# Recurrent layer: reordering of projections, gates and scans, with gate results parked in spare slots and stacked LRU operands moved by DMA

A Trainium2 kernel in Tile, reviewed for correctness before it was run.

## The reference

~~~python
import math
import jax, jax.numpy as jnp
from jax import lax
import numpy as np
D_MODEL = 1024
BATCH = 1
SEQ = 512
DEPTH = 2
CHUNK = 64
N_META = 16
N_A_LAYERS = DEPTH // 2
N_B_LAYERS = DEPTH - N_A_LAYERS
D_RNN = 3 * D_MODEL // 2
N_LRU_BLOCKS = 16
LRU_BLOCK = D_RNN // N_LRU_BLOCKS
LRU_C = 8.0
CONV_A_WIDTH = 4
N_FOX_HEADS = 16
FOX_HEAD_DIM = D_MODEL // N_FOX_HEADS
Q_BLOCK = 128
D_FF = ((8 * D_MODEL // 3 + 255) // 256) * 256
CONV_F_WIDTH = 3
DN_ALPHA = (2 * DEPTH) ** 0.25
DN_BETA = (8 * DEPTH) ** -0.25
LN_EPS = 1e-5
kernel_name = "yoco_rglru_fox_convffn_deepnorm"
def layer_norm(x, g, b):
    xf = x.astype(jnp.float32)
    mu = jnp.mean(xf, axis=-1, keepdims=True)
    var = jnp.mean(jnp.square(xf - mu), axis=-1, keepdims=True)
    y = (xf - mu) * lax.rsqrt(var + LN_EPS)
    return (y * g.astype(jnp.float32) + b.astype(jnp.float32)).astype(x.dtype)
def causal_dwconv(x, w, b):
    width = w.shape[0]
    length = x.shape[1]
    xp = jnp.pad(x, ((0, 0), (width - 1, 0), (0, 0)))
    y = b
    for k in range(width):
        y = y + xp[:, k:k + length] * w[k]
    return y
def rg_lru(x, w_r, b_r, w_i, b_i, lam):
    bsz, length, width = x.shape
    xb = x.reshape(bsz, length, N_LRU_BLOCKS, LRU_BLOCK)
    r = jax.nn.sigmoid(jnp.einsum('blnc,ncd->blnd', xb, w_r).reshape(bsz, length, width) + b_r)
    i = jax.nn.sigmoid(jnp.einsum('blnc,ncd->blnd', xb, w_i).reshape(bsz, length, width) + b_i)
    log_a = -LRU_C * r.astype(jnp.float32) * jax.nn.softplus(-lam.astype(jnp.float32))
    a = jnp.exp(log_a)
    u = jnp.sqrt(-jnp.expm1(2.0 * log_a)) * (i * x).astype(jnp.float32)
    def combine(left, right):
        a1, b1 = left
        a2, b2 = right
        return a1 * a2, a2 * b1 + b2
    _, h = lax.associative_scan(combine, (a, u), axis=1)
    return h.astype(x.dtype)
def recurrent_mixer(x, w_in, conv_w, conv_b, w_r, b_r, w_i, b_i, lam, w_out):
    gr = x @ w_in
    gate, rec = gr[..., :D_RNN], gr[..., D_RNN:]
    rec = causal_dwconv(rec, conv_w, conv_b)
    h = rg_lru(rec, w_r, b_r, w_i, b_i, lam)
    return (jax.nn.gelu(gate) * h) @ w_out
def conv_ffn(x, w_in, conv_w, conv_b, w_out):
    h = causal_dwconv(x @ w_in, conv_w, conv_b)
    gate, val = h[..., :D_FF], h[..., D_FF:]
    return (jax.nn.gelu(gate) * val) @ w_out
def to_heads_padded(t, lp):
    bsz, length, _ = t.shape
    t = t.reshape(bsz, length, N_FOX_HEADS, FOX_HEAD_DIM).transpose(0, 2, 1, 3)
    return jnp.pad(t, ((0, 0), (0, 0), (0, lp - length), (0, 0)))
def shared_kv(x, kv_w, f_b):
    length = x.shape[1]
    lp = -(-length // Q_BLOCK) * Q_BLOCK
    z = x @ kv_w
    k = to_heads_padded(z[..., :D_MODEL], lp)
    v = to_heads_padded(z[..., D_MODEL:2 * D_MODEL], lp)
    log_f = jax.nn.log_sigmoid(z[..., 2 * D_MODEL:].astype(jnp.float32) + f_b.astype(jnp.float32))
    c = jnp.cumsum(log_f, axis=1).transpose(0, 2, 1)
    c = jnp.pad(c, ((0, 0), (0, 0), (0, lp - length)), mode='edge')
    return k, v, c
def forgetting_attention(q, k, v, c):
    lp = q.shape[2]
    scale = q.shape[-1] ** -0.5
    outs = []
    for q0 in range(0, lp, Q_BLOCK):
        end = q0 + Q_BLOCK
        s = jnp.einsum('bhqd,bhkd->bhqk', q[:, :, q0:end], k[:, :, :end]).astype(jnp.float32) * scale
        s = s + c[:, :, q0:end, None] - c[:, :, None, :end]
        mask = jnp.arange(end)[None, :] <= jnp.arange(q0, end)[:, None]
        s = jnp.where(mask, s, -jnp.inf)
        p = jax.nn.softmax(s, axis=-1).astype(v.dtype)
        outs.append(jnp.einsum('bhqk,bhkd->bhqd', p, v[:, :, :end]))
    return jnp.concatenate(outs, axis=2)
def fox_mixer(x, w_in, w_out, k, v, c):
    bsz, length, _ = x.shape
    qg = x @ w_in
    q = to_heads_padded(qg[..., :D_MODEL], k.shape[2])
    o = forgetting_attention(q, k, v, c)[:, :, :length]
    o = o.transpose(0, 2, 1, 3).reshape(bsz, length, D_MODEL)
    return (o * jax.nn.sigmoid(qg[..., D_MODEL:])) @ w_out
def setup_inputs(seed: int = 0) -> dict:
    key = jax.random.key(seed)
    ks = jax.random.split(key, 24)
    f32 = jnp.float32
    d = D_MODEL
    def nrm(k, shape, scale):
        return jax.random.normal(k, shape, f32) * scale
    u = jax.random.uniform(ks[9], (N_A_LAYERS, D_RNN), f32, 0.9, 0.999)
    a0 = u ** (1.0 / LRU_C)
    lam = jnp.log(a0) - jnp.log1p(-a0)
    kv_w = jnp.concatenate([
        nrm(ks[11], (d, d), d ** -0.5),
        nrm(ks[12], (d, d), d ** -0.5 * DN_BETA),
        nrm(ks[13], (d, N_FOX_HEADS), d ** -0.5),
    ], axis=1)
    return {
        "x": nrm(ks[0], (BATCH, SEQ, d), 1.0),
        "meta": nrm(ks[1], (N_META, d), 1.0),
        "a_w_in": nrm(ks[2], (N_A_LAYERS, d, 2 * D_RNN), d ** -0.5),
        "a_conv_w": nrm(ks[3], (N_A_LAYERS, CONV_A_WIDTH, D_RNN), CONV_A_WIDTH ** -0.5),
        "a_conv_b": nrm(ks[4], (N_A_LAYERS, D_RNN), 0.02),
        "a_w_r": nrm(ks[5], (N_A_LAYERS, N_LRU_BLOCKS, LRU_BLOCK, LRU_BLOCK), LRU_BLOCK ** -0.5),
        "a_b_r": nrm(ks[6], (N_A_LAYERS, D_RNN), 0.02),
        "a_w_i": nrm(ks[7], (N_A_LAYERS, N_LRU_BLOCKS, LRU_BLOCK, LRU_BLOCK), LRU_BLOCK ** -0.5),
        "a_b_i": nrm(ks[8], (N_A_LAYERS, D_RNN), 0.02),
        "a_lambda": lam,
        "a_w_out": nrm(ks[10], (N_A_LAYERS, D_RNN, d), D_RNN ** -0.5 * DN_BETA),
        "kv_w": kv_w,
        "kv_f_b": jax.random.uniform(ks[14], (N_FOX_HEADS,), f32, 1.0, 4.0),
        "b_w_in": nrm(ks[15], (N_B_LAYERS, d, 2 * d), d ** -0.5),
        "b_w_out": nrm(ks[16], (N_B_LAYERS, d, d), d ** -0.5 * DN_BETA),
        "f_w_in": nrm(ks[17], (DEPTH, d, 2 * D_FF), d ** -0.5),
        "f_conv_w": nrm(ks[18], (DEPTH, CONV_F_WIDTH, 2 * D_FF), CONV_F_WIDTH ** -0.5),
        "f_conv_b": nrm(ks[19], (DEPTH, 2 * D_FF), 0.02),
        "f_w_out": nrm(ks[20], (DEPTH, D_FF, d), D_FF ** -0.5 * DN_BETA),
        "ln1_g": 1.0 + nrm(ks[21], (DEPTH, d), 0.02),
        "ln1_b": nrm(ks[22], (DEPTH, d), 0.02),
        "ln2_g": 1.0 + nrm(ks[23], (DEPTH, d), 0.02),
        "ln2_b": nrm(jax.random.fold_in(key, 99), (DEPTH, d), 0.02),
    }
def reference(x, meta, a_w_in, a_conv_w, a_conv_b, a_w_r, a_b_r, a_w_i, a_b_i, a_lambda, a_w_out,
              kv_w, kv_f_b, b_w_in, b_w_out, f_w_in, f_conv_w, f_conv_b, f_w_out,
              ln1_g, ln1_b, ln2_g, ln2_b):
    bsz = x.shape[0]
    h = jnp.concatenate([jnp.broadcast_to(meta.astype(x.dtype), (bsz, N_META, D_MODEL)), x], axis=1)
    k = v = c = None
    for layer in range(DEPTH):
        if layer < N_A_LAYERS:
            mix = recurrent_mixer(h, a_w_in[layer], a_conv_w[layer], a_conv_b[layer],
                                  a_w_r[layer], a_b_r[layer], a_w_i[layer], a_b_i[layer],
                                  a_lambda[layer], a_w_out[layer])
        else:
            if layer == N_A_LAYERS:
                k, v, c = shared_kv(h, kv_w, kv_f_b)
            j = layer - N_A_LAYERS
            mix = fox_mixer(h, b_w_in[j], b_w_out[j], k, v, c)
        h = layer_norm(DN_ALPHA * h + mix, ln1_g[layer], ln1_b[layer])
        ffn = conv_ffn(h, f_w_in[layer], f_conv_w[layer], f_conv_b[layer], f_w_out[layer])
        h = layer_norm(DN_ALPHA * h + ffn, ln2_g[layer], ln2_b[layer])
    return h[:, N_META:]
_drawn_inputs = setup_inputs
def setup_inputs(seed=0):
    import zlib
    import numpy as np
    out = dict(_drawn_inputs(seed))
    spreads = {}
    factors = {'a_b_r': 64.0,
     'a_b_i': 58.895,
     'kv_f_b': 166.704,
     'f_conv_b': 6.282,
     'kv_w': 3.006,
     'b_w_in': 4.486,
     'b_w_out': 3.584}
    for name, (base, spread) in spreads.items():
        noise = np.random.default_rng([zlib.crc32(name.encode()), seed]).standard_normal(out[name].shape)
        drawn = base * np.exp(spread * noise) if base else spread * noise
        out[name] = __import__('jax').numpy.asarray(drawn.astype(out[name].dtype))
    for name, factor in factors.items():
        out[name] = (out[name] * factor).astype(out[name].dtype)
    return out
~~~

## The kernel before

This version passed the check below.

Parts that the change does not touch are left out, as marked.

~~~python
import math
from contextlib import ExitStack
import concourse.bass as bass
import concourse.tile as tile
from concourse import mybir
from concourse._compat import with_exitstack
F32 = mybir.dt.float32
F32R = mybir.dt.float32r
AF = mybir.ActivationFunctionType
ALU = mybir.AluOpType
AX = mybir.AxisListType
D, SEQ, META = 1024, 512, 16
T = SEQ + META
RNN, FF, HEADS, HD = 1536, 2816, 16, 64
KD, KR, KF = D // 128, RNN // 128, FF // 128
ALPHA = 4.0 ** 0.25
EPS = 1e-5
PAD = 4
SLOT = PAD + T
NG, NL = 45, 3
AHEAD, EARLY, URGENT = 50, 200, 200
BEFORE = "g0 g0 g1 g1"
SUMMED = "p1 p1"
STARTED = "v1 p1 p1"
PLAN = [
    "- v1 v1 v1", "v1 p2 p2 p2", "g2 p2 g2 -", "p3 p3 p3 p3", "- g3 g3 p4", "p4 g4 p4 p4", "v2 v2 v2 v2", "v2 g4 p5 p5",
    "p5 p5 g5 g5", "p6 p6 p6 p6", "v3 v3 v3 v3+p7", "v3 g6 p7 p7", "p7 - g6 g7", "g7 e e e", "e e e e", "- e e e"]
LRU_W = 960
LRU_AT = {"00": 0, "11": 128, "22": 256, "2": 384, "1": 416, "mid": 544, "12": 672, "10": 704, "mid lo": 832}
ORDER = "R3 R4 R5 S0 L0 R6 S1 R7 R8 L1 R9 S2 R10 R11 L2 G0 S3 G1 L3 G2 F0 F1 F2 G3 F3 " \
    "G4 F4 G5 F5 G6 F6 G7 G8 G9 F7 F8 F9 G10 F10 G11 F11"
P_ACW, P_ACB, P_BR, P_BI, P_LAM = 0, 48, 60, 72, 84
P_FC = 96
P_LN = P_FC + 2 * 4 * 44
NPRM = P_LN + 2 * 4 * 8
class Slot:
    def __init__(self, ap):
        self.f, self.r = ap.bitcast(F32), ap.bitcast(F32R)
class Memory:
    def __init__(self, pool, n, name):
        self.pool, self.idle, self.count, self.name = pool, list(range(n)), 0, name
    def take(self, dtype):
        p = Place()
        p.owner, p.i = self, self.idle.pop(0)
        self.count += 1
        p.ap = self.pool.tile([128, 2 * SLOT], dtype, tag=f"{self.name}{p.i}", bufs=1, name=f"{self.name}_{self.count}")
        p.slots = [Slot(p.ap[:, :SLOT]), Slot(p.ap[:, SLOT:])]
        return p
class Place:
    def __getitem__(self, j):
        return self.slots[j]
    def free(self):
        self.owner.idle.append(self.i)
@with_exitstack
def trunk(ctx: ExitStack, tc: tile.TileContext, d, out):
    nc = tc.nc
    const = ctx.enter_context(tc.tile_pool(name="const", bufs=1))
    psum = ctx.enter_context(tc.tile_pool(name="psum", bufs=1, space=bass.MemoryType.PSUM))
    mem, loads = Memory(const, NG, "g"), Memory(const, NL, "l")
    turn, reserved = [0], set()
    def fresh_bank(i):
        return psum.tile([128, 512], F32, tag=f"b{i}", bufs=1, name="bank")
    def bank():
        while turn[0] % 8 in reserved:
            turn[0] += 1
        turn[0] += 1
        return fresh_bank((turn[0] - 1) % 8)
    prm = const.tile([128, NPRM], F32, name="prm")
    cst = const.tile([128, 272], F32, name="cst")
    small = const.tile([128, 176], F32, name="small")
    ones = const.tile([128, 128], F32, name="ones")
    fb = const.tile([128, HEADS], F32, name="fb")
    ident, tri = cst[:, 0:128], cst[:, 128:256]
    eps = small[:, 36:37]
    def col(i):
        return prm[:, i:i + 1]
    line, late = [None], [None]
    def kept(x, engine):
# ... lines 79 to 83 left out
    def stt(o, a, s, b, op0, op1):
        return kept(nc.vector.scalar_tensor_tensor(o, in0=a, scalar=s, in1=b, op0=op0, op1=op1), "v")
    def act(o, i, f, order=None, **k):
        x = nc.scalar.activation(o, i, f, **k)
        if order:
            tc.stamp_issue_order_token(x.ins, order)
            return x
        return kept(x, "a")
# ... lines 92 to 98 left out
    class Weights:
        def __init__(self, ap, per=8, width=128, pool=None, pool_step=1, soon=AHEAD):
            self.ap, self.per, self.width, self.pool, self.pool_step, self.soon = ap, per, width, pool, pool_step, soon
            self.live = {}
        def lows(self, n):
            by_pool = self.pool is not None and n >= self.pool and (n - self.pool) % self.pool_step == 0
            return nc.gpsimd if by_pool else nc.vector
        def get(self, i, engine=None):
            n = i // self.per
            if n not in self.live:
                w = self.per * self.width
                raw, hi, lo = loads.take(F32), mem.take(F32R), mem.take(F32R)
                with tc.high_priority(EARLY):
                    nc.sync.dma_start(raw.ap[:, :w], self.ap[n])
                with tc.high_priority(self.soon):
                    line[0] = late[0]
                    kept(nc.scalar.copy(hi.ap[:, :w], raw.ap[:, :w]), "a")
                    tt(engine or self.lows(n), lo.ap[:, :w], raw.ap[:, :w], hi.ap[:, :w].bitcast(F32), ALU.subtract)
                    line[0] = None
                raw.free()
                self.live[n] = hi, lo
            hi, lo = self.live[n]
            s = slice((i % self.per) * self.width, (i % self.per + 1) * self.width)
            return hi.ap[:, s], lo.ap[:, s]
        def ahead(self, n):
            for i in range(n):
                self.get(i * self.per)
        def drop(self, upto):
            for n in sorted(self.live):
                if (n + 1) * self.per <= upto:
                    for p in self.live.pop(n):
                        p.free()
    def mm(ps, w, x, first, last):
        nc.tensor.matmul(ps, lhsT=w, rhs=x, start=first, stop=last)
    def turned(ps, x):
        nc.tensor.transpose(ps, x, ident[:x.shape[0], :x.shape[0]])
    def project(ps, W, base, xs, cols, n=None, k0=0, between={}):
        n = n or len(xs)
        for k, x in enumerate(xs, k0):
            if k in between:
                between[k]()
            wh, wl = W.get(base + k)
            xh, xl = x[0].r[:, cols], x[1].r[:, cols]
            mm(ps, wh, xh, k == 0, False)
            mm(ps, wh, xl, False, False)
            mm(ps, wl, xh, False, k == n - 1)
    def project_all(units, xs, between={}):
        n = len(xs)
        for k, x in enumerate(xs):
            if k in between:
                between[k]()
            for ps, W, base, cols in units:
                project(ps, W, base, [x], cols, n, k)
    def split(p, src, cols, rows=slice(0, 128), func=AF.Copy, **k):
        act(p[0].r[rows, cols], src, AF.Copy)
        tt(nc.vector, p[1].r[rows, cols], src, p[0].f[rows, cols], ALU.subtract)
    def split_half(p, src, cols):
        act(p[0].r[:, cols], src, AF.Copy, scale=0.5)
        stt(p[1].r[:, cols], src, 0.5, p[0].f[:, cols], ALU.mult, ALU.subtract)
    def tok(a, n):
        return slice(PAD + a, PAD + a + n)
    A = slice(PAD, SLOT)
    nc.vector.memset(ones, 1.0 / D)
    nc.vector.memset(eps, EPS)
    act(small[:, 37:38], eps, AF.Sigmoid)
    warm = fresh_bank(7)
    for _ in range(11):
        nc.tensor.matmul(warm[:, 0:128], lhsT=ones, rhs=ones, start=True, stop=True)
    xs, x32 = [], [mem.take(F32) for _ in range(KD // 2)]
    W_rec0, W_rec = Weights(d["w_rec0"], per=3, pool=4), Weights(d["w_rec"], pool=1, pool_step=2)
    for k in range(KD):
        p = mem.take(F32R)
        for s in (p[0], p[1]):
            nc.gpsimd.memset(s.f[:, :PAD], 0.0)
        xs.append(p)
    for k in range(KD):
        w = x32[k // 2][k % 2].f[:, A]
        with tc.high_priority(EARLY):
            nc.sync.dma_start(w, d["x"][k])
        W_rec0.get(3 * k)
        with tc.high_priority(AHEAD):
            split(xs[k], w, A)
        if k == 3:
            nc.sync.dma_start(prm, d["prm"])
    def log1p_series(o, e, t1, t2):
        nc.vector.tensor_scalar(t1, e, 2.0, None, op0=ALU.add)
        nc.vector.reciprocal(t2, t1)
        tt(nc.vector, t1, e, t2, ALU.mult)
        tt(nc.vector, t2, t1, t1, ALU.mult)
        nc.vector.tensor_scalar(o, t2, 1.0 / 15.0, None, op0=ALU.mult)
        for n in (13, 11, 9, 7, 5, 3):
            stt(o, o, 1.0 / n, t2, ALU.add, ALU.mult)
        stt(o, o, 1.0, t1, ALU.add, ALU.mult)
        nc.vector.tensor_scalar(o, o, 2.0, None, op0=ALU.mult)
    m8, p4 = small[:, 0:12], small[:, 12:24]
    def decay_rates():
        lam = prm[:, P_LAM:P_LAM + KR]
        w0, w1, w2, w3 = (small[:, 40 + 12 * i:52 + 12 * i] for i in range(4))
        act(w0, lam, AF.Abs)
        act(w0, w0, AF.Exp, scale=-1.0)
        log1p_series(w3, w0, w1, w2)
        nc.vector.tensor_scalar(w1, lam, -1.0, 0.0, op0=ALU.mult, op1=ALU.max)
        tt(nc.vector, w1, w1, w3, ALU.add)
        nc.vector.tensor_scalar(m8, w1, -8.0, None, op0=ALU.mult)
        nc.vector.tensor_scalar(p4, w1, 4.0, None, op0=ALU.mult)
        nc.sync.dma_start(cst, d["cst"])
        nc.sync.dma_start(fb, d["fb"])
    class Norm:
        open = rest = None
        short = False
        def __init__(self, old, old32, halves, layer, which, tail, keep=True):
            self.old, self.old32, self.halves, self.tail, self.keep = old, old32, halves, tail, keep
            self.base = P_LN + (layer * 4 + which * 2) * 8
            self.rp, self.banks, self.script = None, {}, "fff|fm|f|f|f|fsss|fsss|fsssssssss".split("|")
        def r(self, m, c):
            return self.rp[m // 2][m % 2].f[:, c]
        def add(self, m, h, ps, first, final):
            t0, n = self.halves[h]
            c = tok(t0, n)
            if self.rp is None:
                self.rp = self.old32 or [mem.take(F32) for _ in range(KD // 2)]
            r = self.r(m, c)
            early = KD - self.tail
            if final and m >= early:
                in_line(self.late)(m, h, c, ps[:, :n])
                return
            if first and self.old32:
                stt(r, self.old32[m // 2][m % 2].f[:, c], ALPHA, ps[:, :n], ALU.mult, ALU.add)
            elif first:
                hi, lo = self.old[m].slots
                stt(r, lo.f[:, c], ALPHA, ps[:, :n], ALU.mult, ALU.add)
                stt(r, hi.f[:, c], ALPHA, r, ALU.mult, ALU.add)
            else:
                tt(nc.vector, r, r, ps[:, :n], ALU.add)
            if not final:
                return
            if m == 0 and h == 0:
                self.S, self.Q, self.X = mem.take(F32), mem.take(F32), mem.take(F32)
            S, s = self.S[0].f[:, c], self.S[1].f[:, c]
            if m == 1:
                tt(nc.gpsimd, S, self.r(0, c), r, ALU.add)
            elif 1 < m < early:
                tt(nc.vector if m == early - 1 else nc.gpsimd, S, S, r, ALU.add)
        def begin_all(self, m):
            if self.rp is None:
                self.rp = [mem.take(F32) for _ in range(KD // 2)]
            for t0, n in self.halves:
                c = tok(t0, n)
                r = self.r(m, c)
                hi, lo = self.old[m].slots
                nc.gpsimd.tensor_tensor(r, hi.f[:, c], lo.f[:, c], op=ALU.add)
                nc.gpsimd.tensor_scalar(r, r, ALPHA, 0.0, op0=ALU.mult, op1=ALU.add)
        def sum(self, m, h, ps):
            t0, n = self.halves[h]
# ... lines 253 to 262 left out
        def centred(self, h, first=False):
            whole = self.short and h == 1
            t0, n = self.halves[h]
            c = tok(t0, n)
# ... lines 267 to 269 left out
            def begin():
                mean = bank()[:, :n]
                mm(mean, ones, S, True, True)
                act(s, mean, AF.Copy, scale=KD / early)
                stt(S, s, -float(early), S, ALU.mult, ALU.add)
            @in_line
            def one(k):
                r = self.r(k, c)
                if k < early or not first:
                    tt(nc.vector, r, r, s, ALU.subtract)
                elif self.old32:
                    stt(r, self.old32[k // 2][k % 2].f[:, c], ALPHA, s, ALU.mult, ALU.subtract)
                else:
                    hi, lo = self.old[k].slots
                    stt(r, lo.f[:, c], ALPHA, s, ALU.mult, ALU.subtract)
                    stt(r, hi.f[:, c], ALPHA, r, ALU.mult, ALU.add)
                if k < early or whole:
# ... lines 287 to 295 left out
        def square(self, m, h, c, whole=False):
            r, q = self.r(m, c), self.Q[0].f[:, c]
            e = nc.vector if m >= KD - self.tail and not whole else nc.gpsimd
            if m == 0:
                act(q, r, AF.Square)
# ... lines 301 to 309 left out
        def its_bank(self, i, h):
            if h == 0 and i not in self.banks:
                b = bank()
                self.banks[i] = (turn[0] - 1) % 8
                return b
            return fresh_bank(self.banks[i])
        @in_line
        def measure(self, h):
            t0 = self.halves[h][0]
            w, at = self.places(h)
            B = len(at)
# ... lines 321 to 328 left out
            tt(nc.vector, v, sh, sh, ALU.mult)
            tt(nc.vector, v, ps[:w, 4:4 + B], v, ALU.subtract)
            act(v, v, AF.Sqrt, bias=eps[:w])
            self.v = v
# ... lines 333 to 338 left out
        def begin(self, h):
# ... lines 340 to 348 left out
            s = self.S[1].f[:, c]
            act(s, self.shift[:, :n], AF.Copy)
            act(self.Q[0].f[:, c], self.rstd[:, :n], AF.Copy)
            for m in range(KD):
                r = self.r(m, c)
                if m < 3:
                    tt(nc.vector, r, r, self.shift[:, :n], ALU.subtract)
                else:
                    tt(nc.gpsimd, r, r, s, ALU.subtract)
        def chunk(self, h, m, new):
            t0, n = self.halves[h]
# ... lines 360 to 365 left out
            self.lows()
            self.open = p[1].r[:, c], r, b, p[0].f[:, c], ALU.add, ALU.subtract
        def lows(self):
            if self.open:
# ... lines 370 to 391 left out
    class LastNorm(Norm):
# ... lines 393 to 403 left out
        def measure(self, h, parts=None):
            t0, n = self.halves[h]
            w, at = self.places(h)
            B = len(at)
# ... lines 408 to 411 left out
            tt(nc.vector, v, sh, sh, ALU.mult)
            tt(nc.vector, v, self.stat[1][:w, 0:B], v, ALU.subtract)
            act(v, v, AF.Sqrt, bias=eps[:w])
            act(self.S[1].f[:, tok(t0, n)], self.shift[:, :n], AF.Copy)
            self.v = v
        def begin(self, h):
# ... lines 418 to 424 left out
            for m in range(KD):
                r = self.r(m, c)
                if m < 3:
                    tt(nc.vector, r, r, self.shift[:, :n], ALU.subtract)
                else:
                    tt(nc.gpsimd, r, r, self.S[1].f[:, c], ALU.subtract)
        def chunk(self, h, m, new):
            t0, n = self.halves[h]
# ... lines 433 to 436 left out
            act(r, r, AF.Identity, bias=col(self.base + 8 + m))
            if h == 1 and m >= 6:
                nc.sync.dma_start(out[m][:, o], r)
            elif m % 2:
                pair = self.rp[m // 2].ap.rearrange("p (s x) -> p s x", s=2)
                nc.sync.dma_start(out[m - 1:m + 1].rearrange("s p x -> p s x")[:, :, o], pair[:, :, c])
    def out_products(W, base, ins, norm, m, h, held={}, between={}, get=bank):
        K = len(ins)
# ... lines 445 to 448 left out
        else:
            ps, k = get(), 0
        project(ps[:, :n], W, base + m * K, ins[k:], tok(t0, n), K, k, between)
        if h == 1:
            W.drop(base + (m + 1) * K)
        return ps
    def out_unit(W, base, ins, norm, m, h, first, final, held={}, between={}, get=bank):
        norm.add(m, h, out_products(W, base, ins, norm, m, h, held, between, get), first, final)
    def out_hold(W, base, ins, K, norm, m, h):
        t0, w = norm.halves[h]
        ps = bank()
        reserved.add((turn[0] - 1) % 8)
        project(ps[:, :w], W, base + m * K, ins, tok(t0, w), K)
        return ps, len(ins), (turn[0] - 1) % 8
    def out_last(W, base, ins, norm, first, following, held={}):
        cut = KD - norm.tail
# ... lines 465 to 470 left out
        K = len(ins)
        for m in range(cut, KD):
            with tc.high_priority(URGENT):
                out_unit(W, base, ins, norm, m, 0, first, True, held)
            if m == cut:
# ... lines 476 to 482 left out
        for m in range(cut, KD):
            with tc.high_priority(URGENT):
                out_unit(W, base, ins, norm, m, 1, first, True, {}, hooks.get(m, {}))
                if m > cut and m < KD - 1:
                    step(1)
        for p in ins + (norm.old if first and not norm.old32 else []):
            p.free()
        return new
    def out_short(parts, norm, following, held):
        cut, norm.short = KD - norm.tail, True
        def ahead(i):
            late[0] = "norm"
            following.get(i * KD, nc.gpsimd if i == 3 else nc.vector)
            late[0] = None
        for m in range(cut):
            for h in range(2):
                out_unit(*parts[m], norm, m, h, False, True, held)
        waiting = {}
        with tc.high_priority(URGENT):
            for m in range(cut, KD):
                waiting[m] = out_products(*parts[m], norm, m, 0, held)
# ... lines 504 to 513 left out
        for m in range(cut, KD):
            with tc.high_priority(URGENT):
                W, base, ins = parts[m]
                ps = out_products(W, base, ins, norm, m, 1, {}, hooks if m == KD - 1 else {})
                in_line(norm.sum)(m, 1, ps)
            for i in early.get(m, ()):
                ahead(i)
        reserved.clear()
        turn[0] = 4
        norm.rest = norm.centred(1)
        norm.script = "cfcfcfcc|c|f|f|fcfc|c|fmsfsf|fssssssss".split("|")
        for p in parts[KD - 1][2]:
            p.free()
        return norm.new
    def out_end(W, base, ins, norm, held):
        cut = KD - norm.tail
        last = KD - 1
        norm.steps = [norm.spread(i, None) for i in range(2)]
        with tc.high_priority(URGENT):
            for h in range(2):
                for m in range(KD):
                    between = {}
                    if h and m == last:
                        between[len(ins) - 1] = lambda: norm.sums(1, (norm.S[0], norm.Q[0]), True, False)
                    ps = out_products(W, base, ins, norm, m, h, held, between)
                    if m == cut:
                        norm.center(h, False)
                    if h and m == last:
                        in_line(norm.sum)(m, h, ps)
                    else:
                        norm.add(m, h, ps, False, True)
                    if h and m == 0:
                        norm.measure(0)
                    elif h:
                        next(norm.steps[0], None)
                        next(norm.steps[0], None)
            x = (norm.X[0], norm.X[1], norm.Q[1])[last % 3]
            c = tok(*norm.halves[1])
            in_line(act)(x.f[:, c], norm.r(last, c), AF.Square)
            norm.measure(1, (norm.rp[last // 2][last % 2], x))
            for _ in norm.steps[1]:
                pass
    def rest(norm):
        first, second = norm.steps
        moves = {"f": lambda: next(first, None), "s": lambda: next(second, None),
                 "m": lambda: norm.measure(1), "c": lambda: next(norm.rest, None)}
        def before(k):
            late[0] = "norm"
            with tc.high_priority(URGENT):
                for move in norm.script[k]:
                    moves[move]()
        return {k: lambda k=k: before(k) for k in range(KD)}
    HALVES = [(0, 272), (272, 256)]
    NEED = [(14, 258), (272, 256)]
    used = {}
    def gbank(first, n):
        used[first] = used.get(first, -1) + 1
        return fresh_bank(first + used[first] % n)
    W_lru, W_gate = Weights(d["w_lru"], per=1, width=LRU_W, pool=0), Weights(d["w_gate"], soon=20)
    xc, ax, stacks = [], [], {}
    def stack(g):
        x0, x1, x2 = xc[3 * g:3 * g + 3]
        p, e = mem.take(F32R), mem.take(F32R)
        first, second, ends = p[0], p[1], e[0]
        f0, f1, f2 = (ax[3 * g + i][1].f for i in range(3))
        stacks[g] = p, e
        def high(o, to, x, of):
            nc.gpsimd.tensor_scalar(o.r[to, A], x[of, A], 1.0, 0.0, op0=ALU.mult, op1=ALU.add)
        def low(o, to, p, x, of):
            tt(nc.vector, o.r[to, A], x[of, A], p[0].f[of, A], ALU.subtract)
        r = [slice(32 * i, 32 * i + 32) for i in range(4)]
        top, bottom = slice(0, 64), slice(64, 128)
        high(ends, r[3], f0, r[3])
        low(ends, r[2], x0, f0, r[3])
        high(first, top, f1, top)
        low(first, bottom, x1, f1, top)
        high(second, bottom, f1, bottom)
        low(second, top, x1, f1, bottom)
        high(ends, r[0], f2, r[0])
        low(ends, r[1], x2, f2, r[0])
    def recurrent_first():
        first = {}
        for k in range(KD):
            for m in range(3):
                for t0, n in HALVES:
                    if k == 0:
                        first[m, t0] = fresh_bank(len(first))
                    project(first[m, t0][:, :n + 4], W_rec0, 3 * k + m - k, xs[k:k + 1], slice(t0, t0 + n + 4), KD, k)
        W_rec0.drop(3 * KD)
        for m in range(3):
            recurrent_in(m, first)
    def recurrent_in(m, first=None):
        q = mem.take(F32)
        x = q[1]
        p = mem.take(F32R)
        for t0, n in HALVES:
            if first:
                ps = first[m, t0]
            else:
                ps = gbank(0, 4)
                project(ps[:, :n + 4], W_rec, (m - 3) * KD, xs, slice(t0, t0 + n + 4))
            c = tok(t0, n)
            act(x.f[:, c], ps[:, 4:n + 4], AF.Identity, scale=col(P_ACW + 36 + m), bias=col(P_ACB + m))
            for j in (2, 1, 0):
                stt(x.f[:, c], ps[:, j + 1:j + 1 + n], col(P_ACW + 12 * j + m), x.f[:, c], ALU.mult, ALU.add)
            with tc.high_priority(50):
                split(p, x.f[:, c], c)
        W_rec.drop((m - 2) * KD)
        xc.append(p)
        ax.append(q)
    def lru(g):
        gates = []
        for mc in range(3):
            m = 3 * g + mc
            ri = mem.take(F32)
            for gate, bias in ((0, P_BR), (1, P_BI)):
                wh, wl = W_lru.get(2 * g + gate)
                p, e = stacks[g]
                x, x1 = xc[3 * g + mc], xc[3 * g + 1]
                parts = {0: [(wh, "1", p[0]), (wl, "10", x1[0])], 1: [(wh, "mid", e[0]), (wl, "mid lo", e[0])],
                         2: [(wh, "2", p[1]), (wl, "12", x1[0])]}[mc]
                parts = [(wh, str(11 * mc).zfill(2), x[0]), (wh, str(11 * mc).zfill(2), x[1]), (wl, str(11 * mc).zfill(2), x[0])] + parts
                for t0, n in HALVES:
                    ps = gbank(4, 4)
                    c = tok(t0, n)
                    for i, (w, name, y) in enumerate(parts):
                        o = LRU_AT[name]
                        mm(ps[:, :n], w[:, o:o + 128], y.r[:, c], i == 0, i == len(parts) - 1)
                    act(ri[gate].f[:, c], ps[:, :n], AF.Sigmoid, bias=col(bias + m), order="lru")
            gates.append(ri)
        W_lru.drop(2 * g + 2)
        for p in stacks.pop(g):
            p.free()
        for mc in range(3):
            m = 3 * g + mc
            r = gates[mc][0].f[:, A]
            act(ax[m][0].f[:, A], r, AF.Exp, scale=m8[:, m:m + 1], order="lru")
            act(r, r, AF.Tanh, scale=p4[:, m:m + 1], order="lru")
        for mc in range(3):
            r = gates[mc][0].f[:, A]
            act(r, r, AF.Sqrt, order="lru")
        for mc in range(3):
            m = 3 * g + mc
            r, i = (s.f[:, A] for s in gates[mc].slots)
            a, x = (s.f[:, A] for s in ax[m].slots)
            stt(r, a, 1.0, r, ALU.add, ALU.mult)
            tt(nc.gpsimd, i, i, x, ALU.mult)
            tt(nc.vector, r, r, i, ALU.mult)
            nc.vector.tensor_tensor_scan(x, a, r, initial=0.0, op0=ALU.mult, op1=ALU.add)
            gates[mc].free()
            xc[m].free()
    ps_in = []
    def gate_project(m):
        q = ax[m]
        for t0, n in HALVES:
            ps = gbank(0, 4)
            c = tok(t0, n)
            project(ps[:, :n], W_gate, m * KD, xs, c)
            if m < KR - 3:
                act(q[0].f[:, c], ps[:, :n], AF.Copy)
            else:
                act(q[0].f[:, c], ps[:, :n], AF.Gelu_apprx_tanh, order="lru")
        W_gate.drop((m + 1) * KD)
    def gate_finish(m):
        q, p = ax[m], mem.take(F32R)
        if m < KR - 3:
            act(q[0].f[:, A], q[0].f[:, A], AF.Gelu_apprx_tanh, order="lru")
        tt(nc.vector, q[1].f[:, A], q[0].f[:, A], q[1].f[:, A], ALU.mult)
        split(p, q[1].f[:, A], A)
        q.free()
        ps_in.append(p)
    steps = {"R": recurrent_in, "S": stack, "L": lru, "G": gate_project, "F": gate_finish}
    recurrent_first()
    decay_rates()
    for step in ORDER.split():
        steps[step[0]](int(step[1:]))
    for p in xs:
        p.free()
    W_fin = [Weights(d[f"w_fin{i}"]) for i in range(2)]
    W_aout, norm = Weights(d["w_aout"]), Norm(None, x32, HALVES, 0, 0, 2)
    held = {(0, i): out_hold(W_aout, 0, ps_in[:-1], KR, norm, 0, i) for i in range(2)}
    h = out_last(W_aout, 0, ps_in, norm, True, [(W_fin[0], 4)], held)
    def conv_ffn(layer, before, halves, norm, following):
        h, h32 = before.new, before.rp
        norm.old32 = h32
        W, V = W_fin[layer], Weights(d[f"w_fout{layer}"])
        base = P_FC + layer * 4 * 44
        cols = slice(PAD + halves[0][0], PAD + halves[1][0] + halves[1][1])
        gs, ts = [], {}
        def conv(m, v, half, ps):
            t0, n = halves[half]
            i = base + 22 * v + m
            x = ts[m][v].f[:, tok(t0, n)]
            act(x, ps[:, 2:n + 2], AF.Identity, scale=col(i + 88), bias=col(i + 132))
            stt(x, ps[:, 1:n + 1], col(i + 44), x, ALU.mult, ALU.add)
            stt(x, ps[:, 0:n], col(i), x, ALU.mult, ALU.add)
            if half == 1:
                W.drop((2 * m + v + 1) * KD)
        def part(m, v, half):
            t0, n = halves[half]
            ps = bank()
            return ps[:, :n + 2], W, (2 * m + v) * KD, slice(PAD + t0 - 2, PAD + t0 + n)
        def first_chunks():
            mv = [(m, v) for m in range(2) for v in range(2)]
            for half in range(2):
                units = [part(m, v, half) for m, v in mv]
                project_all(units, h, {} if half else rest(before))
                if half == 0:
                    for m in range(2):
                        ts[m] = mem.take(F32)
                for (m, v), u in zip(mv, units):
                    conv(m, v, half, u[0])
            before.close()
        def gated(m):
            t = ts[m]
            a, b = t[0].f[:, cols], t[1].f[:, cols]
            act(a, a, AF.Gelu_apprx_tanh)
            tt(nc.vector, b, a, b, ALU.mult)
            p = mem.take(F32R)
            split(p, b, cols)
            t.free()
            gs.append(p)
        first_chunks()
        gated(0)
        gated(1)
        half_way = KF // 2
        for m in range(2, KF):
            if m == (4 if layer else 3):
                late[0] = None
            ts[m] = mem.take(F32)
            for v in range(2):
                for half in range(2):
# ... lines 746 to 748 left out
            if m == half_way:
# ... lines 750 to 752 left out
                for p in gs:
                    p.free()
                gs = []
            gated(m)
        for p in h:
            p.free()
        if isinstance(norm, LastNorm):
            held = {(i, 0): out_hold(V, KD * half_way, gs[:-1], half_way, norm, i, 0) for i in range(2)}
# ... lines 761 to 767 left out
    R = slice(0, HEADS)
    zf, lf, cs = mem.take(F32), mem.take(F32R), mem.take(F32R)
    z, e, t1, t2, lg = (zf[0].f[:, 80 * i:80 * i + 80] for i in range(5))
    xm, upto = cs[1].r[:, :48 * KD], lf.ap[:, 160:160 + SEQ]
    raw = loads.take(F32)
    nc.sync.dma_start(raw.ap[:, :SEQ], d["upto"])
    nc.gpsimd.tensor_scalar(upto, raw.ap[:, :SEQ], 1.0, 0.0, op0=ALU.mult, op1=ALU.add)
    raw.free()
    nc.gpsimd.memset(z[:, :HEADS], 0.0)
    def forget():
        act(e, z, AF.Abs)
        act(e, e, AF.Exp, scale=-1.0)
        log1p_series(lg, e, t1, t2)
        stt(z, z, 0.0, lg, ALU.min, ALU.subtract)
        hi, lo = lf.ap[:, 0:80], lf.ap[:, 80:160]
        act(hi, z, AF.Copy)
        tt(nc.vector, lo, z, hi.bitcast(F32), ALU.subtract)
    def forget_sums():
        for t0, n in HALVES:
            c = tok(t0, n)
            ps = gbank(6, 2)[:HEADS, :n]
            blocks = [(b, a, w) for b, (a, w) in enumerate(VT) if a < t0 + n]
            for b, a, w in blocks:
                x = max(a, t0)
                u = min(x - a, SEQ - (t0 + n - x))
                for j in range(2):
                    i = 80 * j + HEADS * b
                    mm(ps[:, x - t0:], lf.ap[:w, i:i + HEADS], upto[:w, u:u + t0 + n - x], b == j == 0, j == 1 and b == blocks[-1][0])
            C = [cs[0].r[32 * i:32 * i + HEADS, c] for i in range(4)]
            act(C[0], ps, AF.Copy)
            tt(nc.vector, C[1], ps, cs[0].f[R, c], ALU.subtract)
            act(C[2], ps, AF.Copy, scale=-1.0)
            tt(nc.vector, C[3], cs[0].f[R, c], ps, ALU.subtract)
        lf.free()
        zf.free()
    sg, sg0 = [], const.tile([128, 8, 2], F32, name="sg0")
    def gate_unit(m, half, ps=None):
        t0, n = NEED[half]
        if m % 2 == 0 and half == 0:
            sg.append(mem.take(F32))
        c = tok(t0, n)
        if ps is None:
            ps = gbank(0, 2)
            project(ps[:, :n], W_g, m * KD, h, c)
        o = sg[m // 2][m % 2].f
        act(o[:, c], ps[:, :n], AF.Tanh, scale=0.5)
        if half == 0:
            nc.gpsimd.tensor_copy(sg0[:, m, :], o[:, tok(14, 2)])
        else:
            W_g.drop((m + 1) * KD)
    W_v = Weights(d["w_v"], per=4, width=256, pool=2, soon=80)
    VT = [(0, 16)] + [(16 + 128 * i, 128) for i in range(4)]
    V = {}
    def value_weights(quarter, k):
        return W_v.get((quarter - 1) * KD + k) if quarter else W_v0.get(k)
    def value_part(quarter, ti, ps, k):
        n = VT[ti][1]
# ... lines 825 to 834 left out
        mm(ps, xm[:, 48 * k:48 * k + 48], wh, k == 0, k == KD - 1)
        if not k:
            mm(ps[:n], xm[:, 48 * k:48 * k + n], wl, False, False)
    def value_place(quarter, ti, ps):
        w = 256 if quarter else 256 + HEADS
        return ps[:VT[ti][1] if ti else 48, :w]
    def value_done(quarter, ti, ps):
        ch, c0 = quarter // 2, quarter % 2 * 256
        n = VT[ti][1]
        if c0 == 0:
            V[ti, ch] = mem.take(F32R)
        v = V[ti, ch]
        o = slice(c0, c0 + 256)
        if ti == 0:
            if c0 == 0:
                nc.gpsimd.memset(v[0].f[0:80, :512], 0.0)
            room = mem.take(F32)
            x = room.ap[:META, :ps.shape[1]]
            act(x, ps[32:48], AF.Copy)
            tt(nc.vector, x, x, ps[:n], ALU.add)
            ps = x
            act(v[0].r[0:16, o], x[:, :256], AF.Copy)
            act(v[0].r[32:48, o], x[:, :256], AF.Copy)
            tt(nc.vector, v[0].r[64:80, o], x[:, :256], v[0].f[0:16, o], ALU.subtract)
# ... lines 859 to 875 left out
    QB, KB = [[mem.take(F32R) for _ in range(2)] for _ in range(2)]
    PM, MP = mem.take(F32R), mem.take(F32R)
# ... lines 878 to 888 left out
    def pair_unit(j, which, half, ps=None):
# ... lines 890 to 894 left out
        W = W_q if which else W_k
# ... lines 896 to 926 left out
    m0 = const.tile([2, HEADS, META], F32, name="m0")
    st0 = const.tile([2, 3, HEADS], F32, name="st0")
    heads = {}
    def scores(i):
        j, hp = i // 2, i % 2
        ka, qa, kb, qb = pairs[j][0], pairs[j][1], KB[j % 2], QB[j % 2]
        XY = mem.take(F32)
        Z = heads[i - 1][2] if hp else mem.take(F32)
        X, Y, Z0 = XY[0], XY[1], Z[hp]
        P = [None, X.f[:, 0:144], X.f[:, 144:416], Y.f[:, 0:400], Z0.f[:, 0:528]]
# ... lines 937 to 976 left out
    def weigh_early(i):
        P = heads[i][0]
# ... lines 979 to 1170 left out
    conv_ffn(1, norm, halves, LastNorm(None, None, halves, 1, 1, 4, keep=False), [])
def _tiles(w, order=None):
    k, m = w.shape
    return w.reshape(k // 128, 128, m // 128, 128).transpose(2, 0, 1, 3)
# ... lines 1175 to 1236 left out
def kernel(**inputs):
# ... lines 1238 to 1242 left out
    aps = {k: nc.dram_tensor(k + "_d", v.shape, mybir.dt.from_np(v.dtype), kind="ExternalInput").ap() for k, v in arrays.items()}
    out = nc.dram_tensor("out_d", (KD, 128, SEQ), F32, kind="ExternalOutput").ap()
# ... lines 1245 to 1251 left out
~~~

## The change

The change interleaves the gate projections with the recurrent projections and the LRU groups, so that the tensor engine has work while each scan runs. A gate projected before its group's scan goes into a spare "room" slot, two gates per room; after the scan it goes into the freed half of `ax[m]`. The stacked high and low operands of the LRU matmuls are copied across partitions by DMA instead of being rebuilt on GpSimd and VectorE. The parameter load is split, and the decay rates are computed while the inputs still arrive.

~~~diff
--- before.py
+++ after.py
@@ -26,10 +26,10 @@
     "- v1 v1 v1", "v1 p2 p2 p2", "g2 p2 g2 -", "p3 p3 p3 p3", "- g3 g3 p4", "p4 g4 p4 p4", "v2 v2 v2 v2", "v2 g4 p5 p5",
     "p5 p5 g5 g5", "p6 p6 p6 p6", "v3 v3 v3 v3+p7", "v3 g6 p7 p7", "p7 - g6 g7", "g7 e e e", "e e e e", "- e e e"]
 LRU_W = 960
 LRU_AT = {"00": 0, "11": 128, "22": 256, "2": 384, "1": 416, "mid": 544, "12": 672, "10": 704, "mid lo": 832}
-ORDER = "R3 R4 R5 S0 L0 R6 S1 R7 R8 L1 R9 S2 R10 R11 L2 G0 S3 G1 L3 G2 F0 F1 F2 G3 F3 " \
-    "G4 F4 G5 F5 G6 F6 G7 G8 G9 F7 F8 F9 G10 F10 G11 F11"
+ORDER = "S0 G0 R3 R4 G1 L0 R5 S1 G2 R6 G3 R7 L1 F0 F1 F2 R8 S2 G4 R9 G5 R10 L2 F3 F4 F5 G6 R11 S3 G7 G8 G9 " \
+    "L3 F6 F7 F8 G10 G11 F9 F10 F11"
 P_ACW, P_ACB, P_BR, P_BI, P_LAM = 0, 48, 60, 72, 84
 P_FC = 96
 P_LN = P_FC + 2 * 4 * 44
 NPRM = P_LN + 2 * 4 * 8
@@ -170,17 +170,8 @@
         p = mem.take(F32R)
         for s in (p[0], p[1]):
             nc.gpsimd.memset(s.f[:, :PAD], 0.0)
         xs.append(p)
-    for k in range(KD):
-        w = x32[k // 2][k % 2].f[:, A]
-        with tc.high_priority(EARLY):
-            nc.sync.dma_start(w, d["x"][k])
-        W_rec0.get(3 * k)
-        with tc.high_priority(AHEAD):
-            split(xs[k], w, A)
-        if k == 3:
-            nc.sync.dma_start(prm, d["prm"])
     def log1p_series(o, e, t1, t2):
         nc.vector.tensor_scalar(t1, e, 2.0, None, op0=ALU.add)
         nc.vector.reciprocal(t2, t1)
         tt(nc.vector, t1, e, t2, ALU.mult)
@@ -202,8 +193,20 @@
         nc.vector.tensor_scalar(m8, w1, -8.0, None, op0=ALU.mult)
         nc.vector.tensor_scalar(p4, w1, 4.0, None, op0=ALU.mult)
         nc.sync.dma_start(cst, d["cst"])
         nc.sync.dma_start(fb, d["fb"])
+    for k in range(KD):
+        w = x32[k // 2][k % 2].f[:, A]
+        with tc.high_priority(EARLY):
+            nc.sync.dma_start(w, d["x"][k])
+        W_rec0.get(3 * k)
+        with tc.high_priority(AHEAD):
+            split(xs[k], w, A)
+        if k == 1:
+            nc.sync.dma_start(prm[:, :P_FC], d["prm"][:, :P_FC])
+        if k == KD - 1:
+            nc.sync.dma_start(prm[:, P_FC:], d["prm"][:, P_FC:])
+            decay_rates()
     class Norm:
         open = rest = None
         short = False
         def __init__(self, old, old32, halves, layer, which, tail, keep=True):
@@ -574,24 +577,22 @@
     def stack(g):
         x0, x1, x2 = xc[3 * g:3 * g + 3]
         p, e = mem.take(F32R), mem.take(F32R)
         first, second, ends = p[0], p[1], e[0]
-        f0, f1, f2 = (ax[3 * g + i][1].f for i in range(3))
         stacks[g] = p, e
-        def high(o, to, x, of):
-            nc.gpsimd.tensor_scalar(o.r[to, A], x[of, A], 1.0, 0.0, op0=ALU.mult, op1=ALU.add)
-        def low(o, to, p, x, of):
-            tt(nc.vector, o.r[to, A], x[of, A], p[0].f[of, A], ALU.subtract)
+        def move(o, to, x, of):
+            nc.sync.dma_start(o.f[to, A], x.f[of, A])
         r = [slice(32 * i, 32 * i + 32) for i in range(4)]
         top, bottom = slice(0, 64), slice(64, 128)
-        high(ends, r[3], f0, r[3])
-        low(ends, r[2], x0, f0, r[3])
-        high(first, top, f1, top)
-        low(first, bottom, x1, f1, top)
-        high(second, bottom, f1, bottom)
-        low(second, top, x1, f1, bottom)
-        high(ends, r[0], f2, r[0])
-        low(ends, r[1], x2, f2, r[0])
+        with tc.high_priority(EARLY):
+            move(first, top, x1[0], top)
+            move(first, bottom, x1[1], top)
+            move(ends, r[3], x0[0], r[3])
+            move(ends, r[2], x0[1], r[3])
+            move(ends, r[0], x2[0], r[0])
+            move(ends, r[1], x2[1], r[0])
+            move(second, bottom, x1[0], bottom)
+            move(second, top, x1[1], bottom)
     def recurrent_first():
         first = {}
         for k in range(KD):
             for m in range(3):
@@ -641,8 +642,9 @@
                         mm(ps[:, :n], w[:, o:o + 128], y.r[:, c], i == 0, i == len(parts) - 1)
                     act(ri[gate].f[:, c], ps[:, :n], AF.Sigmoid, bias=col(bias + m), order="lru")
             gates.append(ri)
         W_lru.drop(2 * g + 2)
+        scanned.add(g)
         for p in stacks.pop(g):
             p.free()
         for mc in range(3):
             m = 3 * g + mc
@@ -656,36 +658,46 @@
             m = 3 * g + mc
             r, i = (s.f[:, A] for s in gates[mc].slots)
             a, x = (s.f[:, A] for s in ax[m].slots)
             stt(r, a, 1.0, r, ALU.add, ALU.mult)
-            tt(nc.gpsimd, i, i, x, ALU.mult)
+            tt(nc.vector, i, i, x, ALU.mult)
             tt(nc.vector, r, r, i, ALU.mult)
             nc.vector.tensor_tensor_scan(x, a, r, initial=0.0, op0=ALU.mult, op1=ALU.add)
             gates[mc].free()
             xc[m].free()
-    ps_in = []
+    ps_in, gated_by, scanned, room, rooms = [], {}, set(), [], {}
     def gate_project(m):
-        q = ax[m]
+        if m // 3 in scanned:
+            o = ax[m][0]
+        else:
+            if len(rooms) % 2 == 0:
+                room.append(mem.take(F32))
+            o = room[-1][len(rooms) % 2]
+            rooms[m] = room[-1]
+        gated_by[m] = o
         for t0, n in HALVES:
-            ps = gbank(0, 4)
+            ps = gate_bank(m, t0)
             c = tok(t0, n)
             project(ps[:, :n], W_gate, m * KD, xs, c)
-            if m < KR - 3:
-                act(q[0].f[:, c], ps[:, :n], AF.Copy)
+            if m < KR - 2:
+                act(o.f[:, c], ps[:, :n], AF.Copy)
             else:
-                act(q[0].f[:, c], ps[:, :n], AF.Gelu_apprx_tanh, order="lru")
+                act(o.f[:, c], ps[:, :n], AF.Gelu_apprx_tanh, order="lru")
         W_gate.drop((m + 1) * KD)
+    def gate_bank(m, t0):
+        return fresh_bank(6 + (t0 > 0)) if m == 0 else gbank(0, 4)
     def gate_finish(m):
-        q, p = ax[m], mem.take(F32R)
-        if m < KR - 3:
-            act(q[0].f[:, A], q[0].f[:, A], AF.Gelu_apprx_tanh, order="lru")
-        tt(nc.vector, q[1].f[:, A], q[0].f[:, A], q[1].f[:, A], ALU.mult)
+        q, p, o = ax[m], mem.take(F32R), gated_by[m].f[:, A]
+        if m < KR - 2:
+            act(o, o, AF.Gelu_apprx_tanh, order="lru")
+        tt(nc.vector, q[1].f[:, A], o, q[1].f[:, A], ALU.mult)
         split(p, q[1].f[:, A], A)
         q.free()
+        if m in rooms and rooms[m] not in [rooms[k] for k in rooms if k > m]:
+            rooms[m].free()
         ps_in.append(p)
     steps = {"R": recurrent_in, "S": stack, "L": lru, "G": gate_project, "F": gate_finish}
     recurrent_first()
-    decay_rates()
     for step in ORDER.split():
         steps[step[0]](int(step[1:]))
     for p in xs:
         p.free()
~~~

## The check

The check is the build for the chip, then a run in the instruction-level simulator with its race detector on. The run must end, and the outputs must be finite and agree with the reference within bounds. The ways it can end:

A. it passes
B. a data race: two accesses to the same memory (SBUF, PSUM or DRAM) that nothing orders, a PSUM bank conflict among them
C. a semaphore race: a wait that different increments can meet, or an increment or clear that is not ordered with a wait and can change what the wait sees
D. deadlock or hang: instructions wait on each other for ever, whether the build finds the cycle, the simulator stops, or the run times out
E. NaN or inf turns up in an output or on the way
F. wrong values: finite, but they differ from the reference by more than the check allows
G. a read of memory that was never written or still holds another tile's data, or an access out of bounds
H. the build refuses the kernel: no space, an operand or instruction that the hardware rules do not allow, or a check of the builder such as low-precision accumulation
I. the chip stops the program with an error

## The review, before the run

**Step order.** S0 to S3 each follow the three R steps they need, each L follows its S, and F0 to F11 run in order, so `ps_in` stays in order. All of these hold.

**Stack by DMA.** The eight `move` calls give the same layout as the old `high`/`low` calls. Examples are `first` top = high of x1 and `first` bottom = low of x1. Both sides use the `.f` view, so nothing is cast. The Trainium skill's "DMA: Bandwidth & Descriptors" page allows a cast only from GpSimd, and these DMAs are on sync. The bits are already rounded by `split`. A remaining doubt is a builder rule that F32R operands must come from a rounding instruction. The passing version already reads F32 memsets through `.r`.

**PSUM.** `recurrent_first` holds banks 0 to 5. G0 takes banks 6 and 7 through `gate_bank`, and all later use rotates with tracked dependencies. Safe.

**Parameters.** `decay_rates` reads only `P_LAM`, which lies inside the first part `prm[:, :P_FC]`. `log1p_series` and `decay_rates` are now defined before the loop. Safe.

**Gate targets.** `ax[m][0]` is used only once `m // 3 in scanned`, after the scan has consumed `a`. G10 and G11 follow L3 and apply Gelu directly, matching `m < KR - 2` in `gate_finish`. Safe.

**Rooms (least trust).** The gates that take the room path are:
- G0 and G1, before L0, share room 0.
- G3, before L1, finds `len(rooms)` = 2 and takes room 1, half 0.
- G9, before L3, finds `len(rooms)` = 3, which is odd, so it uses `room[-1][1]`: half 1 of room 1.

F3 stands before G9 in `ORDER`. At F3 `rooms` holds keys 0, 1 and 3. The test `rooms[m] not in [rooms[k] for k in rooms if k > m]` compares against an empty list, so room 1 is freed. G9 then writes into a freed place, F9 reads it, and F9 frees it a second time.

**Is the index handed out in between?** Just after F3 these places are live:
- `x32`: 4
- `xs`: 8
- `ax` 4 to 10: 7
- `xc` 9 and 10: 2
- `ps_in`: 4

That is 25 of 45, so 20 are idle, and room 1's index is last because `idle` is a FIFO. The following takes are:
- F4: 1
- F5: 1
- G6: 2
- R11: 4
- S3: 2
- G7, G8, G9: 2 each

That makes 16. L3 then takes `ri` (17), the two places of `W_lru.get(6)` (18, 19) and the high part of `W_lru.get(7)` (20). Take 20 is room 1's index: same tag, `bufs=1`.

**Consequence.** The new tile's first write is `nc.scalar.copy(hi.ap[:, :w], raw.ap[:, :w])`. It must wait for the old room tile to be released, and that release waits for every accessor, including F9's `tt(nc.vector, q[1].f[:, A], o, q[1].f[:, A], ALU.mult)`. F9 needs `ax[9][1]`, which L3's scan writes. The scan needs gate 1's sigmoid for m = 9, and so the matmul that reads this very `hi`. The chain is hi, room release, F9, scan, gate-1 matmul, hi: a closed cycle over one slot. No reordering breaks it, so slot allocation should report a deadlock at build.

The count does not need to be exact. `ri` (17) and both places of `W_lru.get(6)` (18, 19) would close the same cycle.

**Other slot counts.** While `ORDER` runs, the lowest idle count is 7, inside L2, so `pop(0)` never finds an empty list there, and tracing likely finishes. The double free would later put one index in `idle` more than once.

**Numerics.** Moving `i * x` from GpSimd to VectorE leaves the formula unchanged.

Chances: A 4%, B 1%, C 1%, D 84%, E 1%, F 1%, G 4%, H 4%, I 0%.

Forecast: D

## The result

The version deadlocked.

~~~text
DeadlockException: Deadlock detected!
Tile g_131_2062 (needed by I-2065, InstTensorCopy from kernel.py::115) is waiting for a slot of tag 'g15' of pool 'const' (bufs=1); all of that tag's slots are held by g_69_993.
Tile l_38_2305 (needed by I-2308, InstDMACopy from kernel.py::112) is waiting for a slot of tag 'l1' of pool 'const' (bufs=1); all of that tag's slots are held by l_35_2061.
Tile l_42_2510 (needed by I-2513, InstDMACopy from kernel.py::112) is waiting for a slot of tag 'l2' of pool 'const' (bufs=1); all of that tag's slots are held by l_39_2335.
Tile l_43_2582 (needed by I-2585, InstDMACopy from kernel.py::112) is waiting for a slot of tag 'l0' of pool 'const' (bufs=1); all of that tag's slots are held by l_40_2408.
If the tiles on a line above must be live at the same time, raise bufs= for their tag or give some of them another tag.
  line 1257, in kernel: with tile.TileContext(nc) as tc:
~~~

## The repair

A later version passed the same check. Against the failing version:

~~~diff
--- before.py
+++ after.py
@@ -663,22 +663,23 @@
             tt(nc.vector, r, r, i, ALU.mult)
             nc.vector.tensor_tensor_scan(x, a, r, initial=0.0, op0=ALU.mult, op1=ALU.add)
             gates[mc].free()
             xc[m].free()
     ps_in, gated_by, scanned, room, rooms = [], {}, set(), [], {}
     def gate_project(m):
         if m // 3 in scanned:
             o = ax[m][0]
         else:
-            if len(rooms) % 2 == 0:
-                room.append(mem.take(F32))
-            o = room[-1][len(rooms) % 2]
-            rooms[m] = room[-1]
+            if not room:
+                place = mem.take(F32)
+                room.extend((place, i) for i in range(2))
+            place, i = room.pop(0)
+            o, rooms[m] = place[i], place
         gated_by[m] = o
         for t0, n in HALVES:
             ps = gate_bank(m, t0)
             c = tok(t0, n)
             project(ps[:, :n], W_gate, m * KD, xs, c)
             if m < KR - 2:
                 act(o.f[:, c], ps[:, :n], AF.Copy)
             else:
                 act(o.f[:, c], ps[:, :n], AF.Gelu_apprx_tanh, order="lru")
@@ -686,20 +687,23 @@
     def gate_bank(m, t0):
         return fresh_bank(6 + (t0 > 0)) if m == 0 else gbank(0, 4)
     def gate_finish(m):
         q, p, o = ax[m], mem.take(F32R), gated_by[m].f[:, A]
         if m < KR - 2:
             act(o, o, AF.Gelu_apprx_tanh, order="lru")
         tt(nc.vector, q[1].f[:, A], o, q[1].f[:, A], ALU.mult)
         split(p, q[1].f[:, A], A)
         q.free()
-        if m in rooms and rooms[m] not in [rooms[k] for k in rooms if k > m]:
-            rooms[m].free()
+        if m in rooms:
+            place = rooms.pop(m)
+            if place not in rooms.values():
+                room.clear()
+                place.free()
         ps_in.append(p)
     steps = {"R": recurrent_in, "S": stack, "L": lru, "G": gate_project, "F": gate_finish}
     recurrent_first()
     for step in ORDER.split():
         steps[step[0]](int(step[1:]))
     for p in xs:
         p.free()
     W_fin = [Weights(d[f"w_fin{i}"]) for i in range(2)]
     W_aout, norm = Weights(d["w_aout"]), Norm(None, x32, HALVES, 0, 0, 2)
~~~

## Which parts matter

Each of these was run through the same check:

- only the part of the repair at lines 672 to 675 (from `if len(rooms) % 2 == 0:`) of the failing version: deadlocked, as before
- only the part of the repair at lines 695 to 696 (from `if m in rooms and rooms[m] not in [rooms[k] for k in rooms if k > m]:`) of the failing version: passed the check

## Why

**The fault.** The ledger of spare places goes wrong at these lines of `gate_project`:

`if len(rooms) % 2 == 0:`
`o = room[-1][len(rooms) % 2]`

and at this test in `gate_finish`:

`if m in rooms and rooms[m] not in [rooms[k] for k in rooms if k > m]:`

The test asks only about gates projected so far. Freeing a place removes neither its keys from `rooms` nor the place from `room`.

By `ORDER`, G0, G1, G3 and G9 come before their group's scan and take the room path. G0 and G1 share the first place, and G3 takes a second. At F3 no key above 3 exists, so the second place is freed. At G9, `rooms` still has keys 0, 1 and 3. Its length is odd, so G9 is given half 1 of the freed place.

**Reaching the message.** `Memory.take` numbers tiles by `self.count`. The takes run as follows:
- `x32`, `xs`, `W_rec0` and `recurrent_first` use 4 + 8 + 16 + 6 = 34.
- S0 to R6 use 35 to 68, so G3's place is take 69, `g_69_993`. Following the FIFO of idle indices gives it index 15, tag `g15`.
- The steps up to L2 end at 110, and F3 takes 111. After F3, 25 places are live and 20 indices are idle, with 15 last.
- F4 to G9 use 112 to 127. L3's first `ri` is 128, and `W_lru.get(6)` is 129 and 130. The `hi` of `W_lru.get(7)` is 131, `g_131_2062`, and gets index 15. Its first write is the copy at line 115.

In code order the holder `g_69` is taken at G3 and the waiter `g_131` in L3, but the holder's last use, F9, comes after L3. The copy into `g_131` waits for `g_69` to be released. That release waits for F9's `tt(nc.vector, q[1].f[:, A], o, q[1].f[:, A], ALU.mult)`. F9 needs L3's scan output in `ax[9][1]`. The scan needs the second gate's sigmoid, whose matmuls read `g_131`. One slot closes the cycle.

By the same count over `loads`, `l_35` is the raw tile of `W_lru.get(7)`. The blocked copy reads it, so `l_38`, which reuses `l1`, waits as well. How `l_42` and `l_43` come to wait is not settled: `l_39` and `l_40` hold their slots, and the body of `kept` is left out.

**The repair.** The `gate_finish` part alone passed. In that form `place = rooms.pop(m)` does the work: by G9 `rooms` is empty, its length is even, and G9 takes a fresh place. `room.clear()` has no effect on that outcome.

The `gate_project` part alone deadlocked as before. It keeps unused halves in `room`, but nothing removes the freed place's `(place, 1)`, so G9 pops it.

In the full repair both parts act together. `room.clear()` discards leftover halves, so `if not room` takes a new place. This cures the fault, because a freed place can no longer be handed out. The parity rule with only the pops is right for this `ORDER`. An order in which G0 and G1 are the only early gates before F0, and another early gate comes between F0 and F1, would give that gate G1's half (not run).

The DMA stack, the split `prm` load, the earlier `decay_rates`, `gate_bank` and the move of `i * x` to VectorE stand unchanged in the passing version. They are not the cause.

Not settled: what F9's second `free()` of index 15 would do on its own.

## On a chip

The deadlock is found while the kernel is built, so no program reaches a chip. If the same bookkeeping were used with fixed addresses and no tracking of tile lifetimes, the 960-column copy of `hi` would overlap the second half, which starts at column 532 and holds gate 9. That is an inference from the code and was not run.

## The review in hindsight

The review was right, in letter and in mechanism. The deciding step was to run `ORDER` against the state of `rooms` at two moments: "At F3 `rooms` holds keys 0, 1 and 3", where the list of later users is empty, and G9, where the length is odd. It then asked whether the freed index is handed out in between and counted takes. Its "Take 20 is room 1's index" is exact: F3's own take is 111, and the tool names `g_131_2062` waiting for `g_69_993`.

It also did not stop at the double free. It carried the dependence from the slot through F9, the scan and the gate-1 matmul back to `hi`, which separates a deadlock from a harmless reuse or an overwrite.

The doubt it left open about F32R operands written by DMA is closed by the repaired version, which keeps those `move` calls and passed. It did not foresee the three waits on `l` slots, which its verdict did not need. There is no real flaw.

## What to carry to other kernels

When a hand-written allocator frees a place, check that every other record of it (keys, spare halves, "last" pointers) is dropped at the same moment. A test for "no later user" that looks only at users registered so far goes wrong when the schedule puts a release before a later request and the ledger can still hand that request the freed place.
Replay the actual step order against the ledger, note its contents at each take and free, and count takes in the idle queue to see who receives the index next. If the new tile of that slot feeds something the old tile's last user needs, the slot closes a cycle.
